# Hybrid attention and SSM block: output-store scheduling in the SSM and attention streams, PSUM layout of the SSM Toeplitz matrices, and the reciprocal square root of both norms

A Trainium2 kernel in Tile, reviewed for correctness before it was run.

## The reference

~~~python
import math
import jax, jax.numpy as jnp
from jax import lax
import numpy as np
D_MODEL = 1024
BATCH = 1
SEQ = 2048
DEPTH = 1
ATTN_HEADS = 8
KV_HEADS = 2
Q_PER_KV = ATTN_HEADS // KV_HEADS
HEAD_DIM = 64
D_ATTN = ATTN_HEADS * HEAD_DIM
D_KV = KV_HEADS * HEAD_DIM
WINDOW = 128
BLOCK = 128
NUM_BUCKETS = 32
MAX_DISTANCE = 128
D_SSM = 512
SSM_GROUP = 16
N_SSM_GROUPS = D_SSM // SSM_GROUP
SSM_STATE = 64
N_DIRS = 2
N_BRANCHES = 2
EPS = 1e-6
NEG_INF = -1e30
D_IN = D_ATTN + 2 * D_KV + D_ATTN + 2 * D_SSM + N_BRANCHES * D_MODEL
SPLITS = (D_ATTN,
          D_ATTN + D_KV,
          D_ATTN + 2 * D_KV,
          2 * D_ATTN + 2 * D_KV,
          2 * D_ATTN + 2 * D_KV + D_SSM,
          2 * D_ATTN + 2 * D_KV + 2 * D_SSM)
kernel_name = "hybrid_gated_swa_s5_block"
def rms_norm(x, g):
    x32 = x.astype(jnp.float32)
    y = x32 * lax.rsqrt(jnp.mean(x32 * x32, axis=-1, keepdims=True) + EPS)
    return (y * g.astype(jnp.float32)).astype(x.dtype)
def t5_bucket(rel):
    half = NUM_BUCKETS // 2
    ret = (rel > 0).astype(jnp.int32) * half
    n = jnp.abs(rel)
    max_exact = half // 2
    nf = jnp.maximum(n, 1).astype(jnp.float32)
    large = max_exact + (jnp.log(nf / max_exact) / math.log(MAX_DISTANCE / max_exact)
                         * (half - max_exact)).astype(jnp.int32)
    large = jnp.minimum(large, half - 1)
    return ret + jnp.where(n < max_exact, n, large)
def band_windows(t, nb):
    b = t.shape[0]
    tp = jnp.pad(t, ((0, 0), (BLOCK, BLOCK), (0, 0), (0, 0)))
    tb = tp.reshape(b, nb + 2, BLOCK, KV_HEADS, HEAD_DIM)
    return jnp.concatenate([tb[:, :-2], tb[:, 1:-1], tb[:, 2:]], axis=2)
def windowed_gqa(q, k, v, sink, rel_table):
    b, s, _ = q.shape
    nb = s // BLOCK
    q = q.reshape(b, nb, BLOCK, KV_HEADS, Q_PER_KV, HEAD_DIM)
    kw = band_windows(k.reshape(b, s, KV_HEADS, HEAD_DIM), nb)
    vw = band_windows(v.reshape(b, s, KV_HEADS, HEAD_DIM), nb)
    scores = jnp.einsum('bnqhgd,bnkhd->bnhgqk', q, kw).astype(jnp.float32) * (HEAD_DIM ** -0.5)
    rel = (jnp.arange(3 * BLOCK)[None, :] - BLOCK) - jnp.arange(BLOCK)[:, None]
    bias = rel_table.astype(jnp.float32)[t5_bucket(rel)]
    bias = jnp.transpose(bias, (2, 0, 1)).reshape(KV_HEADS, Q_PER_KV, BLOCK, 3 * BLOCK)
    kpos = jnp.arange(nb)[:, None] * BLOCK - BLOCK + jnp.arange(3 * BLOCK)[None, :]
    valid = (jnp.abs(rel) <= WINDOW)[None] & ((kpos >= 0) & (kpos < s))[:, None, :]
    scores = jnp.where(valid[None, :, None, None], scores + bias, NEG_INF)
    sk = sink.astype(jnp.float32).reshape(KV_HEADS, Q_PER_KV)[None, None, :, :, None, None]
    m = jnp.maximum(scores.max(axis=-1, keepdims=True), sk)
    p = jnp.exp(scores - m)
    probs = p / (p.sum(axis=-1, keepdims=True) + jnp.exp(sk - m))
    o = jnp.einsum('bnhgqk,bnkhd->bnqhgd', probs.astype(v.dtype), vw)
    return o.reshape(b, s, D_ATTN)
def _scan_op(e1, e2):
    a1, b1 = e1
    a2, b2 = e2
    return a1 * a2, a2 * b1 + b2
def s5_bidirectional(u, a_re, a_im, log_dt, b_re, b_im, c_re, c_im, d_skip):
    bsz, s, _ = u.shape
    f32 = jnp.float32
    ut = jnp.swapaxes(u.astype(f32).reshape(bsz, s, N_SSM_GROUPS, SSM_GROUP), 0, 1)
    y = ut * d_skip.astype(f32).reshape(N_SSM_GROUPS, SSM_GROUP)
    for d in range(N_DIRS):
        lam = lax.complex(a_re[d].astype(f32), a_im[d].astype(f32))
        dt = jnp.exp(log_dt[d].astype(f32))[:, None]
        a_bar = jnp.exp(lam * dt)
        coef = (a_bar - 1.0) / lam
        b_bar = lax.complex(b_re[d].astype(f32), b_im[d].astype(f32)) * coef[..., None]
        bu = lax.complex(jnp.einsum('sbgc,gpc->sbgp', ut, jnp.real(b_bar)),
                         jnp.einsum('sbgc,gpc->sbgp', ut, jnp.imag(b_bar)))
        a_el = jnp.broadcast_to(a_bar[None, None], (s, 1, N_SSM_GROUPS, SSM_STATE))
        _, xs = lax.associative_scan(_scan_op, (a_el, bu), reverse=(d == 1), axis=0)
        y = y + jnp.einsum('sbgp,gcp->sbgc', jnp.real(xs), c_re[d].astype(f32)) \
              - jnp.einsum('sbgp,gcp->sbgc', jnp.imag(xs), c_im[d].astype(f32))
    return jnp.swapaxes(y, 0, 1).reshape(bsz, s, D_SSM)
def setup_inputs(seed: int = 0) -> dict:
    key = jax.random.key(seed)
    ks = jax.random.split(key, 24)
    nrm = lambda k, shape, scale: jax.random.normal(k, shape, jnp.float32) * scale
    L, G, P, C = DEPTH, N_SSM_GROUPS, SSM_STATE, SSM_GROUP
    a_im_init = math.pi * jnp.arange(P, dtype=jnp.float32)
    return {
        "x": nrm(ks[0], (BATCH, SEQ, D_MODEL), 1.0),
        "norm_gain": 1.0 + nrm(ks[1], (L, D_MODEL), 0.02),
        "w_in": nrm(ks[2], (L, D_MODEL, D_IN), D_MODEL ** -0.5),
        "b_gate": nrm(ks[3], (L, N_BRANCHES * D_MODEL), 0.02),
        "attn_sink": nrm(ks[4], (L, ATTN_HEADS), 0.5),
        "rel_bias_table": nrm(ks[5], (NUM_BUCKETS, ATTN_HEADS), 0.5),
        "ssm_a_re": -0.5 + nrm(ks[6], (L, N_DIRS, G, P), 0.01),
        "ssm_a_im": a_im_init + nrm(ks[7], (L, N_DIRS, G, P), 0.01),
        "ssm_log_dt": jax.random.uniform(ks[8], (L, N_DIRS, G), jnp.float32,
                                         math.log(1e-3), math.log(1e-1)),
        "ssm_b_re": nrm(ks[9], (L, N_DIRS, G, P, C), (2 * C) ** -0.5),
        "ssm_b_im": nrm(ks[10], (L, N_DIRS, G, P, C), (2 * C) ** -0.5),
        "ssm_c_re": nrm(ks[11], (L, N_DIRS, G, C, P), (2 * P) ** -0.5),
        "ssm_c_im": nrm(ks[12], (L, N_DIRS, G, C, P), (2 * P) ** -0.5),
        "ssm_d": nrm(ks[13], (L, D_SSM), 1.0),
        "w_glu": nrm(ks[14], (L, D_SSM, D_SSM), D_SSM ** -0.5),
        "b_glu": nrm(ks[15], (L, D_SSM), 0.02),
        "w_branch_attn": nrm(ks[16], (L, D_ATTN, D_MODEL), D_ATTN ** -0.5),
        "w_branch_ssm": nrm(ks[17], (L, D_SSM, D_MODEL), D_SSM ** -0.5),
        "w_out": nrm(ks[18], (L, D_MODEL, D_MODEL), D_MODEL ** -0.5),
        "final_norm_gain": 1.0 + nrm(ks[19], (D_MODEL,), 0.02),
    }
def reference(x, norm_gain, w_in, b_gate, attn_sink, rel_bias_table, ssm_a_re, ssm_a_im,
              ssm_log_dt, ssm_b_re, ssm_b_im, ssm_c_re, ssm_c_im, ssm_d, w_glu, b_glu,
              w_branch_attn, w_branch_ssm, w_out, final_norm_gain):
    for l in range(DEPTH):
        h = rms_norm(x, norm_gain[l])
        proj = jnp.einsum('bsd,de->bse', h, w_in[l])
        q, k, v, z_attn, u_ssm, z_ssm, g = jnp.split(proj, SPLITS, axis=-1)
        g_attn, g_ssm = jnp.split(g + b_gate[l], N_BRANCHES, axis=-1)
        attn = windowed_gqa(q, k, v, attn_sink[l], rel_bias_table) * jax.nn.silu(z_attn)
        y = s5_bidirectional(u_ssm, ssm_a_re[l], ssm_a_im[l], ssm_log_dt[l], ssm_b_re[l],
                             ssm_b_im[l], ssm_c_re[l], ssm_c_im[l], ssm_d[l]).astype(x.dtype)
        y = jax.nn.gelu(y)
        y = y * jax.nn.sigmoid(jnp.einsum('bsc,ce->bse', y, w_glu[l]) + b_glu[l])
        ssm = y * jax.nn.silu(z_ssm)
        merged = jax.nn.sigmoid(g_attn) * jnp.einsum('bsc,cd->bsd', attn, w_branch_attn[l]) \
               + jax.nn.sigmoid(g_ssm) * jnp.einsum('bsc,cd->bsd', ssm, w_branch_ssm[l])
        x = x + jnp.einsum('bsd,de->bse', merged, w_out[l])
    return rms_norm(x, final_norm_gain)
_drawn_inputs = setup_inputs
def setup_inputs(seed=0):
    import zlib
    import numpy as np
    out = dict(_drawn_inputs(seed))
    spreads = {}
    factors = {'norm_gain': 8.0,
     'b_gate': 21.74,
     'attn_sink': 8.0,
     'rel_bias_table': 3.25,
     'ssm_a_re': 64.0,
     'ssm_a_im': 46.2,
     'ssm_log_dt': 46.528,
     'ssm_b_re': 64.0,
     'ssm_b_im': 64.0,
     'ssm_c_re': 64.0,
     'ssm_c_im': 63.936,
     'b_glu': 40.097,
     'final_norm_gain': 8.044}
    for name, (base, spread) in spreads.items():
        noise = np.random.default_rng([zlib.crc32(name.encode()), seed]).standard_normal(out[name].shape)
        drawn = base * np.exp(spread * noise) if base else spread * noise
        out[name] = __import__('jax').numpy.asarray(drawn.astype(out[name].dtype))
    for name, factor in factors.items():
        out[name] = (out[name] * factor).astype(out[name].dtype)
    return out
~~~

## The kernel before

This version deadlocked:

~~~text
DeadlockException: Deadlock detected!
Tile za_6749 (needed by I-6750, InstDMACopy from kernel.py::575) is waiting for a slot of tag 'za' (without tag= or offset=, a tile's tag is its name) of pool 'ap' (bufs=2); all of that tag's slots are held by za_6467, za_6608.
Tile ob_6849 (needed by I-6851, InstTensorTensor from kernel.py::638) is waiting for a slot of tag 'ob' (without tag= or offset=, a tile's tag is its name) of pool 'ap' (bufs=2); all of that tag's slots are held by ob_6600, ob_6707.
If the tiles on a line above must be live at the same time, raise bufs= for their tag or give some of them another tag.
  line 861, in kernel: with _tile.TileContext(nc) as tc:
~~~

Parts that the change does not touch are left out, as marked.

~~~python
from contextlib import ExitStack
import concourse.bass as bass
import concourse.tile as tile
from concourse import mybir
from concourse._compat import with_exitstack
F32 = mybir.dt.float32
F32R = mybir.dt.float32r
I32 = mybir.dt.int32
BF16 = mybir.dt.bfloat16
AF = mybir.ActivationFunctionType
ALU = mybir.AluOpType
AX = mybir.AxisListType
PSUM = bass.MemoryType.PSUM
DRAM = bass.MemoryType.DRAM
S = 2048
D = 1024
KD = 8
BLK = 512
NBLK = 4
COL_Q, COL_K, COL_V, COL_ZA, COL_U, COL_ZS, COL_G = 0, 512, 640, 768, 1280, 1792, 2304
G, P, C, T = 32, 64, 16, 8
M = S // T
GB = 4
@with_exitstack
def kernel_body(
# ... lines 26 to 31 left out
    out,
    dbg=None,
):
    nc = tc.nc
    V, A, Q, PE = nc.vector, nc.scalar, nc.gpsimd, nc.tensor
# ... lines 37 to 39 left out
    dram = ctx.enter_context(tc.tile_pool(name="dram", bufs=1, space=DRAM))
    def scratch(name, shape):
        if dbg and name in dbg:
            return dbg[name]
        return dram.tile(shape, F32, name=name)
# ... lines 45 to 51 left out
    gS = scratch("gS", [2048, S])
    aS = scratch("aS", [512, S])
    sS = scratch("sS", [512, S])
    bS = scratch("bS", [8, 512])
    hS = dram.tile([2, 2, 128, KD, BLK], F32R, name="hS")
    const = ctx.enter_context(tc.tile_pool(name="const", bufs=1))
    wp = ctx.enter_context(tc.tile_pool(name="wp", bufs=1))
    h_pool = ctx.enter_context(ExitStack())
    stg = h_pool.enter_context(tc.tile_pool(name="stg", bufs=4))
    ps = ctx.enter_context(tc.tile_pool(name="ps", bufs=1, space=PSUM))
    PSB = {"pj": 3, "s1": 2, "s2": 2, "s3": 1}
    def bank(tag):
        return ps.tile([128, 512], F32, tag=tag, name=tag, bufs=PSB[tag])
    stores = []
    def store(dst, src):
        stores.append((2, dst, src))
    def flush(all_=False):
        keep = []
        for n, d, s in stores:
            if n <= 0 or all_:
                nc.sync.dma_start(out=d, in_=s)
            else:
                keep.append((n - 1, d, s))
        stores[:] = keep
    sides = []
# ... lines 77 to 88 left out
    def add_side(gen, rate):
        sd = {"gen": gen, "rate": rate, "budget": 0.0, "done": False}
        sides.append(sd)
        return sd
    def drain(sd):
# ... lines 94 to 96 left out
    def load_w(key, src, kt, cols, tag="raw", bufs=2):
        r = wp.tile([128, KD, 128], F32, tag=tag, name="raw", bufs=bufs)
# ... lines 99 to 101 left out
    def split_w(key, kt, cols, tag="w", bufs=3):
        r = wraw.pop(key)
        res = []
        for nm in ("h", "l"):
            t = wp.tile([128, KD, 128], F32R, tag=tag + nm, name=tag + nm, bufs=bufs)
            res.append(t.rearrange("p k c -> p (k c)")[:, 0:kt * cols].rearrange("p (k c) -> p k c", k=kt))
        A.activation(res[0], r, AF.Copy)
        Q.tensor_tensor(res[1], r, res[0].bitcast(F32), ALU.subtract)
        return res
    def mm3(pt, w, r, kt, start=True, stop=True):
        for k in range(kt):
            PE.matmul(pt, w[0][:, k], r[0][:, k], start=start and k == 0, stop=False)
            PE.matmul(pt, w[0][:, k], r[1][:, k], start=False, stop=False)
            PE.matmul(pt, w[1][:, k], r[0][:, k], start=False, stop=stop and k == kt - 1)
    ident = const.tile([128, 128], F32, name="ident")
    nc.sync.dma_start(out=ident, in_=c_ident)
    ngain = const.tile([128, KD], F32, name="ngain")
    nc.sync.dma_start(out=ngain, in_=norm_gain[0].rearrange("(k p) -> p k", p=128))
    hp = h_pool.enter_context(tc.tile_pool(name="hp", bufs=2))
    hblk = {}
    xt = {}
    def load_x(pool, b):
        for i in range(4):
            t = pool.tile([128, D], F32, tag="x", name="x", bufs=6)
            nc.sync.dma_start(out=t, in_=x[b * BLK + i * 128:b * BLK + (i + 1) * 128, :])
            xt[b, i] = t
    def make_h(pool, b):
        ss = pool.tile([128, 4], F32, tag="ss", name="ss", bufs=2)
        for i in range(4):
            junk = pool.tile([128, D], BF16, tag="junk", name="junk", bufs=2)
            A.activation(junk, xt[b, i], AF.Square, accum_out=ss[:, i:i + 1])
        rs = pool.tile([128, 4], F32, tag="rs", name="rs", bufs=2)
        V.tensor_scalar(rs, ss, 1.0 / D, 1e-6, ALU.mult, ALU.add)
        V.tensor_scalar(rs, rs, -0.5, None, ALU.pow)
        for i in range(4):
            V.tensor_scalar_mul(xt[b, i], xt[b, i], rs[:, i:i + 1])
        yield
        hh = hp.tile([128, KD, BLK], F32R, tag="hh", name="hh")
        hl = hp.tile([128, KD, BLK], F32R, tag="hl", name="hl")
        hblk[b] = (hh, hl)
        for k in range(KD):
            pt = bank("s1")
            for i in range(4):
                PE.transpose(pt[:, i * 128:(i + 1) * 128], xt[b, i][:, k * 128:(k + 1) * 128], ident)
            A.activation(hh[:, k], pt, AF.Copy, scale=ngain[:, k:k + 1])
            V.scalar_tensor_tensor(hl[:, k], pt, ngain[:, k:k + 1], hh[:, k].bitcast(F32), ALU.mult, ALU.subtract)
            if k % 2 == 1:
                yield
        for i in range(4):
            xt.pop((b, i))
    bg2 = const.tile([128, 16], F32, name="bg2")
    nc.sync.dma_start(out=bg2, in_=b_gate[0].rearrange("(k p) -> p k", p=128))
    V.tensor_scalar(bg2, bg2, 0.5, None, ALU.mult)
    def proj(kind, e, b, w):
        pt = bank("pj")
        mm3(pt, w, hblk[b], KD)
        tok = slice(b * BLK, (b + 1) * BLK)
        st = stg.tile([128, BLK], F32, tag="st", name="st")
        row = slice(e * 128, (e + 1) * 128)
        if kind == "u":
            sv = st.rearrange("p (j m) -> p j m", j=T)
            A.activation(sv, pt.rearrange("p (m j) -> p j m", j=T), AF.Copy)
            store(uS[row, :, b * 64:(b + 1) * 64], sv)
        elif kind == "k":
            A.activation(st, pt, AF.Copy)
            store(kS[:, tok], st)
        elif kind == "v":
            A.activation(st, pt, AF.Copy)
            p2 = bank("s1")
            for i in range(4):
                PE.transpose(p2[:, i * 128:(i + 1) * 128], st[:, i * 128:(i + 1) * 128], ident)
            s2 = stg.tile([128, BLK], F32, tag="st", name="st")
            A.activation(s2, p2, AF.Copy)
            store(vS[tok, :].rearrange("(a p) c -> p a c", p=128), s2.rearrange("p (a c) -> p a c", a=4))
        elif kind == "q":
            A.activation(st, pt, AF.Copy, scale=0.125)
            store(qS[row, tok], st)
        elif kind in ("za", "zs"):
            th = stg.tile([128, BLK], F32, tag="th", name="th", bufs=2)
            A.activation(th, pt, AF.Tanh, scale=0.5)
            V.scalar_tensor_tensor(st, th, 1.0, pt, ALU.add, ALU.mult)
            store((zaS if kind == "za" else zsS)[row, tok], st)
        else:
            A.activation(st, pt, AF.Tanh, scale=0.5, bias=bg2[:, e:e + 1])
            store(gS[row, tok], st)
        tick(5.2)
    BASE = {"q": COL_Q, "k": COL_K, "v": COL_V, "za": COL_ZA, "u": COL_U, "zs": COL_ZS, "g": COL_G}
# ... lines 189 to 192 left out
    prm = prm_pool.enter_context(tc.tile_pool(name="prm", bufs=1))
    pw_re = prm.tile([128, G, T + 1], F32, name="pw_re")
    pw_im = prm.tile([128, G, T + 1], F32, name="pw_im")
    wi_re = prm.tile([128, G, T], F32, name="wi_re")
    wi_im = prm.tile([128, G, T], F32, name="wi_im")
    wo_re = prm.tile([128, G, T], F32, name="wo_re")
    wo_im = prm.tile([128, G, T], F32, name="wo_im")
    NLEV = 8
    lv_re = prm.tile([128, G, NLEV], F32, name="lv_re")
    lv_im = prm.tile([128, G, NLEV], F32, name="lv_im")
    lv_ni = prm.tile([128, G, NLEV], F32, name="lv_ni")
    lv_sw = prm.tile([128, G, 2, NLEV], F32, name="lv_sw")
    bb_re = prm.tile([128, G, C], F32, name="bb_re")
    bb_im = prm.tile([128, G, C], F32, name="bb_im")
    cc_re = prm.tile([128, G, C], F32, name="cc_re")
    cc_im = prm.tile([128, G, C], F32, name="cc_im")
    dd = prm.tile([C, G], F32, name="dd")
    def ssm_params(pool):
        n_ = [0]
        def sm(shape=(128, G), dt=F32):
            n_[0] += 1
            return pool.tile(list(shape), dt, name=f"sm{n_[0]}")
# ... lines 215 to 219 left out
        for d in range(2):
            V.tensor_copy(raw[:, 2, d * 64:(d + 1) * 64], dt2[:, d:d + 1].to_broadcast([32, 64]))
        for src, dst in ((ssm_b_re, bb_re), (ssm_b_im, bb_im)):
            for d in range(2):
                nc.sync.dma_start(out=dst[d * 64:(d + 1) * 64], in_=src[0, d].rearrange("g p c -> p g c"))
        craw = {}
        for i, src in enumerate((ssm_c_re, ssm_c_im)):
            craw[i] = sm((128, 4, 128))
            for d in range(2):
# ... lines 229 to 234 left out
        yield 0.5
        pt = bank("s2")
        for i in range(3):
            PE.transpose(pt[:, i * 32:(i + 1) * 32], raw[:, i], ident[0:32, 0:32])
        PE.transpose(pt[0:C, 96:128], draw, ident[0:32, 0:32])
        re, im, ld = sm(), sm(), sm()
        V.tensor_copy(re, pt[:, 0:32])
        V.tensor_copy(im, pt[:, 32:64])
        V.tensor_copy(ld, pt[:, 64:96])
        V.tensor_copy(dd, pt[0:C, 96:128])
        for i, dst in enumerate((cc_re, cc_im)):
            pt = bank("s2")
            for a in range(4):
                PE.transpose(pt[:, a * 128:(a + 1) * 128], craw[i][:, a], ident)
            A.activation(dst.rearrange("p g c -> p (g c)"), pt, AF.Copy)
        yield 1.5
        def tt(o, a, b, op):
            V.tensor_tensor(o, a, b, op)
            return o
        def ts(o, a, s1, s2, o1, o2):
            if s2 is None:
                V.tensor_scalar(o, a, s1, None, o1)
            else:
                V.tensor_scalar(o, a, s1, s2, o1, o2)
            return o
        def stt(o, a, s, b, o1, o2):
            V.scalar_tensor_tensor(o, a, s, b, o1, o2)
            return o
        MAGIC = 12582912.0
        def rnd(a, mul):
            o = ts(sm(), a, mul, MAGIC, ALU.mult, ALU.add)
            return ts(o, o, MAGIC, None, ALU.subtract, None)
        def horner(z, cs):
            o = ts(sm(), z, cs[0], cs[1], ALU.mult, ALU.add)
            for c_ in cs[2:]:
                tt(o, o, z, ALU.mult)
                ts(o, o, c_, None, ALU.add, None)
            return o
        def exp_parts(a):
# ... lines 274 to 281 left out
            ts(n, n, 127.0, 0.0, ALU.add, ALU.max)
            ts(n, n, 8388608.0, None, ALU.mult, None)
            ni = sm(dt=I32)
            V.tensor_copy(ni, n)
# ... lines 286 to 302 left out
        tt(par, par, par, ALU.mult)
        sgm1 = ts(sm(), par, -2.0, None, ALU.mult, None)
        sg = ts(sm(), par, -2.0, 1.0, ALU.mult, ALU.add)
        z = tt(sm(), r, r, ALU.mult)
# ... lines 307 to 314 left out
        tt(cm, cm, sgm1, ALU.add)
        cs = ts(sm(), cm, 1.0, None, ALU.add, None)
        yield 5
        ar = tt(pw_re[:, :, 1], ex, cs, ALU.mult)
# ... lines 319 to 354 left out
        for i in range(1, NLEV):
            a = (lv_re[:, :, i - 1], lv_im[:, :, i - 1])
            cmul(lv_re[:, :, i], lv_im[:, :, i], a, a)
        ts(lv_ni, lv_im, -1.0, None, ALU.mult, None)
        V.tensor_copy(lv_sw[:, :, 0], lv_ni)
        V.tensor_copy(lv_sw[:, :, 1], lv_im)
        f, b_ = slice(0, 64), slice(64, 128)
        for dst_i, dst_o, src in ((wi_re, wo_re, pw_re), (wi_im, wo_im, pw_im)):
            V.tensor_copy(dst_i[f], src[f, :, T - 1::-1])
            V.tensor_copy(dst_i[b_], src[b_, :, 0:T])
            V.tensor_copy(dst_o[f], src[f, :, 1:T + 1])
            V.tensor_copy(dst_o[b_], src[b_, :, T:0:-1])
        yield 8
        tb = [sm((128, G, C)) for _ in range(4)]
        crb = cr.unsqueeze(2).to_broadcast([128, G, C])
        cib = ci.unsqueeze(2).to_broadcast([128, G, C])
        tt(tb[0], bb_re, crb, ALU.mult)
        tt(tb[1], bb_im, cib, ALU.mult)
        tt(tb[2], bb_re, cib, ALU.mult)
        tt(tb[3], bb_im, crb, ALU.mult)
        tt(bb_re, tb[0], tb[1], ALU.subtract)
        tt(bb_im, tb[2], tb[3], ALU.add)
        yield 4
    def ssm(pool):
        f, b_ = slice(0, 64), slice(64, 128)
        st = {}
        def prep(i):
            g0 = i * GB
            gs = slice(g0, g0 + GB)
            U = pool.tile([128, GB, M], F32, tag="U", name="U", bufs=2)
            src = uS[g0 * C:(g0 + GB) * C].rearrange("(g c) j m -> c g j m", c=C)
            for j in range(T):
                nc.sync.dma_start(out=U[j * C:(j + 1) * C], in_=src[:, :, j])
            sh = [128, GB, T, C]
            def bc(t, wide):
                return t[:, gs].unsqueeze(3 if wide else 2).to_broadcast(sh)
            tmp = [pool.tile(sh, F32, tag=f"t{n}", name=f"t{n}") for n in range(2)]
            wt = [pool.tile(sh, F32, tag=f"wt{n}", name=f"wt{n}") for n in range(2)]
            wo = [pool.tile(sh, F32, tag=f"wo{n}", name=f"wo{n}", bufs=2) for n in range(2)]
            wir, wii, wor, woi = bc(wi_re, 1), bc(wi_im, 1), bc(wo_re, 1), bc(wo_im, 1)
            bre, bim, cre, cim = bc(bb_re, 0), bc(bb_im, 0), bc(cc_re, 0), bc(cc_im, 0)
            for (o, a, b, c, d, op) in (
                (wt[0], wir, bre, wii, bim, ALU.subtract),
                (wt[1], wir, bim, wii, bre, ALU.add),
                (wo[0], wor, cre, woi, cim, ALU.subtract),
                (wo[1], wor, cim, woi, cre, ALU.add),
            ):
                Q.tensor_tensor(tmp[0], a, b, ALU.mult)
                Q.tensor_tensor(tmp[1], c, d, ALU.mult)
                Q.tensor_tensor(o, tmp[0], tmp[1], op)
            A.activation(wo[1], wo[1], AF.Copy, scale=-1.0)
            ncc = pool.tile([128, GB, C], F32, tag="ncc", name="ncc", bufs=2)
            A.activation(ncc, cc_im[:, gs], AF.Copy, scale=-1.0)
            st[i] = dict(U=U, wt=wt, wo=wo, ncc=ncc)
        def mats(i):
            g0 = i * GB
            s = st[i]
            wt, wo = s["wt"], s["wo"]
            W = pool.tile([128, 2, GB, 128], F32, tag="W", name="W", bufs=2)
            for n in range(2):
                pt = bank("s2")
                for g in range(GB):
                    PE.transpose(pt[:, g * 128:(g + 1) * 128], wt[n][:, g].rearrange("p j c -> p (j c)"), ident)
                A.activation(W[:, n].rearrange("p g c -> p (g c)"), pt, AF.Copy)
            s["W"] = W
            yield 2
            Z = pool.tile([C, GB, 15 * C], F32, tag="Z", name="Z")
            for g2 in range(0, GB, 2):
                pt = bank("s2")
                for g in (g2, g2 + 1):
                    o0 = (g - g2) * 256
                    for n, (bt, ct) in enumerate(((bb_re, cc_re[:, g0 + g]), (bb_im, s["ncc"][:, g]))):
                        fl = wo[n][:, g].rearrange("p j c -> p (j c)")
                        kw = dict(start=n == 0, stop=n == 1)
                        PE.matmul(pt[0:C, o0:o0 + 112], bt[b_, g0 + g], fl[b_, 16:128], **kw)
                        PE.matmul(pt[0:C, o0 + 112:o0 + 128], bt[:, g0 + g], ct, **kw)
                        PE.matmul(pt[0:C, o0 + 128:o0 + 240], bt[f, g0 + g], fl[f, 0:112], **kw)
                V.tensor_copy(Z[:, g2:g2 + 2], pt[0:C].rearrange("p (a b) -> p a b", a=2)[:, :, 0:240])
                yield 2
            dg = pool.tile([C, GB, C], F32, tag="dg", name="dg")
            V.tensor_tensor(
                dg,
                ident[0:C, 0:C].unsqueeze(1).to_broadcast([C, GB, C]),
                dd[:, g0:g0 + GB].unsqueeze(2).to_broadcast([C, GB, C]),
                ALU.mult,
            )
            V.tensor_tensor(Z[:, :, 112:128], Z[:, :, 112:128], dg, ALU.add)
            Mt = pool.tile([128, GB, 128], F32, tag="M", name="M", bufs=2)
# ... lines 443 to 446 left out
        def inject(i):
            s = st[i]
            X = pool.tile([128, GB, 2, M + 2], F32, tag="X", name="X", bufs=2)
            s["X"] = X
            V.memset(X[:, :, :, 0:1], 0.0)
            for g in range(GB):
                pt = bank("s1").rearrange("p (r m) -> p r m", r=2)
                for n in range(2):
                    PE.matmul(pt[:, n], s["W"][:, n, g], s["U"][:, g], start=True, stop=True)
                A.activation(X[f, g, :, 1:M + 1], pt[f], AF.Copy)
                V.tensor_copy(X[b_, g, :, 1:M + 1], pt[b_, :, ::-1])
                yield 1.2
        def scan(i):
            g0 = i * GB
            X = st[i]["X"]
            def fma(dst, src, lev, n):
                if n > 32:
                    for g in range(GB):
                        d, s_ = X[:, g, :, dst], X[:, g, :, src]
                        re = lv_re[:, g0 + g, lev:lev + 1]
                        im = lv_im[:, g0 + g, lev:lev + 1]
                        ni = lv_ni[:, g0 + g, lev:lev + 1]
                        V.scalar_tensor_tensor(d, s_, re, d, ALU.mult, ALU.add)
                        V.scalar_tensor_tensor(d[:, 0], s_[:, 1], ni, d[:, 0], ALU.mult, ALU.add)
                        V.scalar_tensor_tensor(d[:, 1], s_[:, 0], im, d[:, 1], ALU.mult, ALU.add)
                else:
                    sh = [128, GB, 2, n]
                    t = pool.tile([128, GB, 2, 32], F32, tag="ft", name="ft", bufs=2)[:, :, :, 0:n]
                    u = pool.tile([128, GB, 2, 32], F32, tag="fu", name="fu", bufs=2)[:, :, :, 0:n]
                    d, s_ = X[:, :, :, dst], X[:, :, :, src]
                    re = lv_re[:, g0:g0 + GB, lev:lev + 1].unsqueeze(2).to_broadcast(sh)
                    sw = lv_sw[:, g0:g0 + GB, :, lev:lev + 1].to_broadcast(sh)
                    V.tensor_tensor(t, s_, re, ALU.mult)
                    V.tensor_tensor(u, s_[:, :, ::-1], sw, ALU.mult)
# ... lines 481 to 492 left out
        def emit(i):
            s = st[i]
            X = s["X"]
            H = pool.tile([128, GB, 2, M], F32, tag="H", name="H")
            A.activation(H[f], X[f, :, :, 0:M], AF.Copy)
            A.activation(H[b_], X[b_, :, :, M - 1::-1], AF.Copy)
            yield 2
            Y = pool.tile([128, GB, M], F32, tag="Y", name="Y")
            for g2 in range(0, GB, 2):
                pt = bank("s1")
                for g in (g2, g2 + 1):
                    o = pt[:, (g - g2) * M:(g - g2 + 1) * M]
                    PE.matmul(o, s["M"][:, g], s["U"][:, g], start=True, stop=False)
                    for n in range(2):
                        PE.matmul(o, s["wo"][n][:, g].rearrange("p j c -> p (j c)"), H[:, g, n], start=False, stop=n == 1)
                A.activation(Y[:, g2:g2 + 2].rearrange("p g m -> p (g m)"), pt, AF.Copy)
                yield 2.5
            dst = yS[i * GB * C:(i + 1) * GB * C].rearrange("(g c) j m -> c g j m", c=C)
            for j in range(T):
                store(dst[:, :, j], Y[j * C:(j + 1) * C])
            st.pop(i)
            yield 0.3
        NB = G // GB
        prep(0)
        yield 5
        yield from mats(0)
        yield from inject(0)
        for i in range(NB):
            if i + 1 < NB:
# ... lines 522 to 527 left out
    def attention(pool, order):
        bias = pool.tile([128, 8, 384], F32, name="bias", tag="bias", bufs=1)
        bv = pool.tile([8, 512], F32, tag="qr", name="bv", bufs=2)
        oh = pool.tile([32, 512], F32, tag="qs", name="oh", bufs=2)
        tab = pool.tile([32, 8], F32, tag="tab", name="tab", bufs=1)
        mk = pool.tile([8, 512], F32, tag="up", name="mk", bufs=1)
# ... lines 534 to 536 left out
        nsk = pool.tile([128, 8], F32, tag="nsk", name="nsk", bufs=1)
        sk = pool.tile([128, 8], F32, tag="sk", name="sk", bufs=1)
        nc.sync.dma_start(out=sk, in_=attn_sink.partition_broadcast(128))
        V.tensor_scalar(nsk, sk, -1.0, None, ALU.mult)
        pt = bank("s1")
        PE.matmul(pt[0:8], tab, oh, start=True, stop=True)
        V.tensor_tensor(bv, pt[0:8], mk, ALU.add)
        nc.sync.dma_start(out=bS, in_=bv)
# ... lines 545 to 548 left out
        kst = pool.tile([128, 2, 2, S], F32R, tag="kst", name="kst", bufs=1)
        vst = pool.tile([128, S // 128, 2, 128], F32R, tag="vst", name="vst", bufs=1)
        for n in range(7, -1, -1):
            tok = slice(n * 256, (n + 1) * 256)
            kr = pool.tile([128, 2, 256], F32, tag="qr", name="kr", bufs=2)
# ... lines 554 to 558 left out
            Q.tensor_tensor(ka[64:128], kr[64:128], ka[64:128].bitcast(F32), ALU.subtract)
            Q.tensor_tensor(kb[0:64], kr[0:64], kb[0:64].bitcast(F32), ALU.subtract)
            vr = pool.tile([128, 2, 2, 64], F32, tag="ob", name="vr", bufs=2)
            nc.sync.dma_start(out=vr, in_=vS[tok].rearrange("(a p) (h c) -> p a h c", p=128, h=2))
            vh = vst[:, n * 2:(n + 1) * 2, :, 0:64]
            A.activation(vh, vr, AF.Copy)
            Q.tensor_tensor(vst[:, n * 2:(n + 1) * 2, :, 64:128], vr, vh.bitcast(F32), ALU.subtract)
            yield 2
        st = {}
        def load(u):
            n, kv = u
            qr = pool.tile([128, 4, 128], F32, tag="qr", name="qr", bufs=2)
            src = qS[kv * 256:(kv + 1) * 256, n * 128:(n + 1) * 128].rearrange("(h p) t -> p h t", p=64)
            for half in range(2):
                nc.sync.dma_start(out=qr[half * 64:(half + 1) * 64], in_=src)
            za = pool.tile([128, 2, 128], F32, tag="za", name="za", bufs=2)
            nc.sync.dma_start(
                out=za, in_=zaS[kv * 256:(kv + 1) * 256, n * 128:(n + 1) * 128].rearrange("(h p) t -> p h t", p=128)
            )
            st[u] = dict(qr=qr, za=za)
        def scores(u):
            n, kv = u
            s = st[u]
            qs = pool.tile([128, 4, 128], F32R, tag="qs", name="qs", bufs=2)
# ... lines 583 to 588 left out
            p = pool.tile([128, 4, 384], F32, tag="p", name="p", bufs=2)
            sml = pool.tile([128, 8, 4], F32, tag="sml", name="sml", bufs=3)
            mx, nm, es, den, rec = (sml[:, i] for i in range(5))
            s["p"], s["rec"] = p, rec
            hh = slice(kv * 4, kv * 4 + 4)
            for h in range(4):
                pt = bank("s1")
                for r in range(2):
                    PE.matmul(pt[:, 0:w], qs[:, h], kst[:, r, kv, k0 * 128:k1 * 128], start=r == 0, stop=r == 1)
                V.tensor_tensor_reduce(
                    out=p[:, h, 0:w], in0=pt[:, 0:w], in1=bias[:, kv * 4 + h, c0:c0 + w], scale=1.0, scalar=0.0,
                    op0=ALU.add, op1=ALU.max, accum_out=mx[:, h:h + 1],
                )
# ... lines 602 to 613 left out
        def values(u):
            n, kv = u
            s = st.pop(u)
            k0, k1 = s["k"]
            pts = []
            po = bank("s3")
            for kb in range(k0, k1):
                pt = bank("s2")
                for h in range(4):
                    PE.transpose(pt[:, h * 128:(h + 1) * 128], s["p"][:, h, (kb - k0) * 128:(kb - k0 + 1) * 128], ident)
                ph = pool.tile([128, 512], F32R, tag="ph", name="ph", bufs=3)
                pl = pool.tile([128, 512], F32R, tag="pl", name="pl", bufs=3)
                A.activation(ph, pt, AF.Copy)
                V.tensor_tensor(pl, pt, ph.bitcast(F32), ALU.subtract)
                pts.append((ph, pl))
                yield 1.0
            for i, (ph, pl) in enumerate(pts):
                for r, t in enumerate((ph, pl)):
                    PE.matmul(po, vst[:, k0 + i, kv], t, start=i == 0 and r == 0, stop=i == len(pts) - 1 and r == 1)
            up = pool.tile([64, 4, 128], F32, tag="up", name="up", bufs=1)
            ob = pool.tile([128, 2, 128], F32, tag="ob", name="ob", bufs=2)
            A.activation(up, po[64:128].rearrange("p (h t) -> p h t", h=4), AF.Copy)
            pv = po[0:64].rearrange("p (h t) -> p h t", h=4)
            for par in range(2):
                V.tensor_tensor(ob[par * 64:(par + 1) * 64], pv[:, par::2], up[:, par::2], ALU.add)
            V.scalar_tensor_tensor(ob, ob, 0.5, s["za"], ALU.mult, ALU.mult)
            store(
                aS[kv * 256:(kv + 1) * 256, n * 128:(n + 1) * 128].rearrange("(h p) t -> p h t", p=128), ob
            )
            yield 1.5
        load(order[0])
        load(order[1])
        yield from scores(order[0])
        for i, u in enumerate(order):
            if i + 2 < len(order):
                load(order[i + 2])
            if i + 1 < len(order):
                yield from scores(order[i + 1])
            yield from values(u)
    with tc.manual_schedule():
        s1 = ExitStack()
        xp = s1.enter_context(tc.tile_pool(name="xp", bufs=1))
        wI = s1.enter_context(tc.tile_pool(name="wI", bufs=1))
        load_x(xp, 0)
        wlist = [("u", 0), ("u", 1), ("u", 2), ("u", 3), ("k", 0), ("v", 0)]
        wt = {}
        def wprep1(key):
            load_w(key, wcols(*key), KD, 128)
            if len(wt) < 3:
                wt[key] = split_w(key, KD, 128)
                return
            r = wraw.pop(key)
            th = wI.tile([128, KD, 128], F32R, name=f"wh{key[0]}{key[1]}")
            tl = wI.tile([128, KD, 128], F32R, name=f"wl{key[0]}{key[1]}")
# ... lines 668 to 674 left out
        spool = s1.enter_context(tc.tile_pool(name="spool", bufs=1))
        pr = add_side(ssm_params(spool), 0.4)
        for b in range(NBLK):
# ... lines 678 to 683 left out
            gen = make_h(xp, b + 1) if b + 1 < NBLK else iter(())
            for i, key in enumerate(wlist):
                if b == 0 and i + 2 < len(wlist):
                    wprep1(wlist[i + 2])
                proj(key[0], key[1], b, wt[key])
                if not (b == 1 and i == 0):
                    next(gen, None)
            for _ in gen:
                pass
        drain(pr)
        flush(True)
        s1.close()
        order = [(n, kv) for n in list(range(8, 16)) + list(range(7, -1, -1)) for kv in range(2)]
        def chain():
            with tc.tile_pool(name="sp", bufs=1) as sp:
                yield from ssm(sp)
            flush(True)
        def chain2():
            prm_pool.close()
            with tc.tile_pool(name="ap", bufs=1) as ap:
                yield from attention(ap, order)
            flush(True)
        def run_half(tiles, blks):
            load_w(tiles[0], wcols(*tiles[0]), KD, 128)
            nxt = split_w(tiles[0], KD, 128)
            if len(tiles) > 1:
                load_w(tiles[1], wcols(*tiles[1]), KD, 128)
            for i, key in enumerate(tiles):
                w = nxt
                if i + 1 < len(tiles):
# ... lines 714 to 723 left out
        for b in range(2):
            hh = hp.tile([128, KD, BLK], F32R, tag="hh", name="hh")
            hl = hp.tile([128, KD, BLK], F32R, tag="hl", name="hl")
# ... lines 727 to 736 left out
        fp = ctx.enter_context(tc.tile_pool(name="fp", bufs=1))
        wo = fp.tile([128, 2, KD, D], F32R, name="wo")
        for k in range(KD):
            load_w(("o", k), w_out[0, k * 128:(k + 1) * 128, :], 1, D)
            r = wraw.pop(("o", k))[:, 0]
            A.activation(wo[:, 0, k], r, AF.Copy)
            Q.tensor_tensor(wo[:, 1, k], r, wo[:, 0, k].bitcast(F32), ALU.subtract)
        fg = fp.tile([128, D], F32, name="fg")
        nc.sync.dma_start(out=fg, in_=final_norm_gain.partition_broadcast(128))
        bgl = fp.tile([128, 4], F32, name="bgl")
        nc.sync.dma_start(out=bgl, in_=b_glu[0].rearrange("(k p) -> p k", p=128))
        V.tensor_scalar(bgl, bgl, 0.5, None, ALU.mult)
        GC = 0.7978845608028654
        for b in range(NBLK):
            tok = slice(b * BLK, (b + 1) * BLK)
            g2 = fp.tile([128, 4, BLK], F32, tag="g2", name="g2")
            gh = fp.tile([128, 4, BLK], F32R, tag="gh", name="gh")
            gl = fp.tile([128, 4, BLK], F32R, tag="gl", name="gl")
            for e in range(4):
                yt = fp.tile([128, T, 64], F32, tag="yt", name="yt", bufs=2)
                nc.sync.dma_start(out=yt, in_=yS[e * 128:(e + 1) * 128, :, b * 64:(b + 1) * 64])
                yv = yt.rearrange("p j m -> p m j")
                ta = fp.tile([128, BLK], F32, tag="ta", name="ta", bufs=2)
                tb = fp.tile([128, BLK], F32, tag="tb", name="tb", bufs=2)
# ... lines 761 to 765 left out
                A.activation(tb, tb, AF.Tanh, scale=GC)
                V.scalar_tensor_tensor(g2[:, e].rearrange("p (m j) -> p m j", j=T), tbv, 1.0, yv, ALU.add, ALU.mult)
                A.activation(gh[:, e], g2[:, e], AF.Copy)
                V.tensor_tensor(gl[:, e], g2[:, e], gh[:, e].bitcast(F32), ALU.subtract)
            sh = fp.tile([128, 4, BLK], F32R, tag="sh", name="sh")
            sl = fp.tile([128, 4, BLK], F32R, tag="sl", name="sl")
            for e in range(4):
                load_w(("gl", e), w_glu[0, :, e * 128:(e + 1) * 128], 4, 128)
                w = split_w(("gl", e), 4, 128)
                pt = bank("pj")
                mm3(pt, w, (gh, gl), 4)
                ta = fp.tile([128, BLK], F32, tag="ta", name="ta", bufs=2)
                zs = fp.tile([128, BLK], F32, tag="zs", name="zs", bufs=2)
                nc.sync.dma_start(out=zs, in_=zsS[e * 128:(e + 1) * 128, tok])
                A.activation(ta, pt, AF.Tanh, scale=0.25, bias=bgl[:, e:e + 1])
                V.scalar_tensor_tensor(ta, ta, 1.0, g2[:, e], ALU.add, ALU.mult)
                V.tensor_tensor(ta, ta, zs, ALU.mult)
                A.activation(sh[:, e], ta, AF.Copy, scale=0.125)
                V.scalar_tensor_tensor(sl[:, e], ta, 0.125, sh[:, e].bitcast(F32), ALU.mult, ALU.subtract)
            ah = fp.tile([128, 4, BLK], F32R, tag="gh", name="ah")
            al = fp.tile([128, 4, BLK], F32R, tag="gl", name="al")
            for e in range(4):
                ta = fp.tile([128, BLK], F32, tag="zs", name="ar", bufs=2)
                nc.sync.dma_start(out=ta, in_=aS[e * 128:(e + 1) * 128, tok])
                A.activation(ah[:, e], ta, AF.Copy)
                V.tensor_tensor(al[:, e], ta, ah[:, e].bitcast(F32), ALU.subtract)
            mh = fp.tile([128, KD, BLK], F32R, tag="mh", name="mh")
            ml = fp.tile([128, KD, BLK], F32R, tag="ml", name="ml")
            for e in range(KD):
                res = []
                for n, (wsrc, act, tg) in enumerate(((w_branch_attn, (ah, al), "pj"), (w_branch_ssm, (sh, sl), "s1"))):
                    load_w((n, e), wsrc[0, :, e * 128:(e + 1) * 128], 4, 128)
                    w = split_w((n, e), 4, 128)
                    gt = fp.tile([128, BLK], F32, tag=f"gt{n}", name="gt", bufs=2)
                    nc.sync.dma_start(out=gt, in_=gS[n * D + e * 128:n * D + (e + 1) * 128, tok])
                    pt = bank(tg)
                    mm3(pt, w, act, 4)
                    V.scalar_tensor_tensor(gt, gt, 1.0, pt, ALU.add, ALU.mult)
                    res.append(gt)
                V.tensor_tensor(res[0], res[0], res[1], ALU.add)
                A.activation(mh[:, e], res[0], AF.Copy, scale=0.5)
                V.scalar_tensor_tensor(ml[:, e], res[0], 0.5, mh[:, e].bitcast(F32), ALU.mult, ALU.subtract)
            for t in range(4):
                r0 = b * BLK + t * 128
                xr = fp.tile([128, D], F32, tag="xr", name="xr", bufs=2)
                nc.sync.dma_start(out=xr, in_=x[r0:r0 + 128, :])
                for n in range(2):
                    pt = bank("s2")
                    cs = slice(n * 512, (n + 1) * 512)
                    for k in range(KD):
                        ts_ = slice(t * 128, (t + 1) * 128)
                        PE.matmul(pt, mh[:, k, ts_], wo[:, 0, k, cs], start=k == 0, stop=False)
                        PE.matmul(pt, mh[:, k, ts_], wo[:, 1, k, cs], start=False, stop=False)
                        PE.matmul(pt, ml[:, k, ts_], wo[:, 0, k, cs], start=False, stop=k == KD - 1)
                    V.tensor_tensor(xr[:, cs], xr[:, cs], pt, ALU.add)
                sm = fp.tile([128, 2], F32, tag="sm", name="sm", bufs=2)
                jk = fp.tile([128, D], BF16, tag="jk", name="jk", bufs=1)
                A.activation(jk, xr, AF.Square, accum_out=sm[:, 0:1])
                V.tensor_scalar(sm[:, 1:2], sm[:, 0:1], 1.0 / D, 1e-6, ALU.mult, ALU.add)
                V.tensor_scalar(sm[:, 1:2], sm[:, 1:2], -0.5, None, ALU.pow)
                V.scalar_tensor_tensor(xr, xr, sm[:, 1:2], fg, ALU.mult, ALU.mult)
                nc.sync.dma_start(out=out[r0:r0 + 128, :], in_=xr)
                flush()
_INS = ['x', 'norm_gain', 'w_in', 'b_gate', 'attn_sink', 'rel_bias_table', 'ssm_a_re', 'ssm_a_im',
        'ssm_log_dt', 'ssm_b_re', 'ssm_b_im', 'ssm_c_re', 'ssm_c_im', 'ssm_d', 'w_glu', 'b_glu',
        'w_branch_attn', 'w_branch_ssm', 'w_out', 'final_norm_gain']
_OUTS = [((1, 2048, 1024), 'float32')]
def _consts():
    import numpy as _np
# ... lines 835 to 846 left out
def kernel(**inputs):
# ... lines 848 to 854 left out
    for name, a in [(n, _np.ascontiguousarray(inputs[n])) for n in _INS] + _consts():
        arrays[f"in_{name}_dram"] = a
        args.append(nc.dram_tensor(f"in_{name}_dram", a.shape, _mybir.dt.from_np(a.dtype), kind="ExternalInput").ap())
    for i, (shape, dtype) in enumerate(_OUTS):
        dt = _mybir.dt.from_np(_np.dtype(dtype))
        args.append(nc.dram_tensor(f"out_{i}_dram", shape, dt, kind="ExternalOutput").ap())
# ... lines 861 to 866 left out
~~~

## The change

The edit breaks the slot cycle between the `za` prefetch and the `ob` output tiles by holding at most one attention store back and issuing it on the sync queue before the next `ob` is taken. SSM outputs are stored at once from the scalar queue instead of through the deferred list. The Toeplitz kernel matrices are built in two PSUM banks, one per direction, so that each accumulation group finishes before another starts in its bank. The `-0.5` power of both norms moves to GpSimd as a tensor-tensor operation against a constant tile.

~~~diff
--- before.py
+++ after.py
@@ -114,8 +114,10 @@
             PE.matmul(pt, w[0][:, k], r[1][:, k], start=False, stop=False)
             PE.matmul(pt, w[1][:, k], r[0][:, k], start=False, stop=stop and k == kt - 1)
     ident = const.tile([128, 128], F32, name="ident")
     nc.sync.dma_start(out=ident, in_=c_ident)
+    mhalf = const.tile([128, 4], F32, name="mhalf")
+    V.memset(mhalf, -0.5)
     ngain = const.tile([128, KD], F32, name="ngain")
     nc.sync.dma_start(out=ngain, in_=norm_gain[0].rearrange("(k p) -> p k", p=128))
     hp = h_pool.enter_context(tc.tile_pool(name="hp", bufs=2))
     hblk = {}
@@ -131,9 +133,9 @@
             junk = pool.tile([128, D], BF16, tag="junk", name="junk", bufs=2)
             A.activation(junk, xt[b, i], AF.Square, accum_out=ss[:, i:i + 1])
         rs = pool.tile([128, 4], F32, tag="rs", name="rs", bufs=2)
         V.tensor_scalar(rs, ss, 1.0 / D, 1e-6, ALU.mult, ALU.add)
-        V.tensor_scalar(rs, rs, -0.5, None, ALU.pow)
+        Q.tensor_tensor(rs, rs, mhalf, ALU.pow)
         for i in range(4):
             V.tensor_scalar_mul(xt[b, i], xt[b, i], rs[:, i:i + 1])
         yield
         hh = hp.tile([128, KD, BLK], F32R, tag="hh", name="hh")
@@ -418,20 +420,29 @@
                 A.activation(W[:, n].rearrange("p g c -> p (g c)"), pt, AF.Copy)
             s["W"] = W
             yield 2
             Z = pool.tile([C, GB, 15 * C], F32, tag="Z", name="Z")
-            for g2 in range(0, GB, 2):
-                pt = bank("s2")
-                for g in (g2, g2 + 1):
-                    o0 = (g - g2) * 256
-                    for n, (bt, ct) in enumerate(((bb_re, cc_re[:, g0 + g]), (bb_im, s["ncc"][:, g]))):
-                        fl = wo[n][:, g].rearrange("p j c -> p (j c)")
-                        kw = dict(start=n == 0, stop=n == 1)
-                        PE.matmul(pt[0:C, o0:o0 + 112], bt[b_, g0 + g], fl[b_, 16:128], **kw)
-                        PE.matmul(pt[0:C, o0 + 112:o0 + 128], bt[:, g0 + g], ct, **kw)
-                        PE.matmul(pt[0:C, o0 + 128:o0 + 240], bt[f, g0 + g], fl[f, 0:112], **kw)
-                V.tensor_copy(Z[:, g2:g2 + 2], pt[0:C].rearrange("p (a b) -> p a b", a=2)[:, :, 0:240])
-                yield 2
+            pf, pb = bank("s2"), bank("s2")
+            for g in range(GB):
+                o0 = g * 128
+                bt = (bb_re[:, g0 + g], bb_im[:, g0 + g])
+                ct = (cc_re[:, g0 + g], s["ncc"][:, g])
+                fl = [wo[n][:, g].rearrange("p j c -> p (j c)") for n in range(2)]
+                for n in range(2):
+                    kw = dict(start=n == 0, stop=n == 1)
+                    PE.matmul(pf[0:C, o0 + 16:o0 + 128], bt[n][f], fl[n][f, 0:112], **kw)
+                    PE.matmul(pb[0:C, o0:o0 + 112], bt[n][b_], fl[n][b_, 16:128], **kw)
+                if g % 2 == 1:
+                    yield 1
+            for g in range(GB):
+                o0 = g * 128
+                bt = (bb_re[:, g0 + g], bb_im[:, g0 + g])
+                ct = (cc_re[:, g0 + g], s["ncc"][:, g])
+                for n in range(2):
+                    PE.matmul(pf[0:C, o0:o0 + 16], bt[n], ct[n], start=n == 0, stop=n == 1)
+            V.tensor_copy(Z[:, :, 0:112], pb[0:C].rearrange("p (g c) -> p g c", g=GB)[:, :, 0:112])
+            V.tensor_copy(Z[:, :, 112:240], pf[0:C].rearrange("p (g c) -> p g c", g=GB))
+            yield 2
             dg = pool.tile([C, GB, C], F32, tag="dg", name="dg")
             V.tensor_tensor(
                 dg,
                 ident[0:C, 0:C].unsqueeze(1).to_broadcast([C, GB, C]),
@@ -508,9 +519,9 @@
                 A.activation(Y[:, g2:g2 + 2].rearrange("p g m -> p (g m)"), pt, AF.Copy)
                 yield 2.5
             dst = yS[i * GB * C:(i + 1) * GB * C].rearrange("(g c) j m -> c g j m", c=C)
             for j in range(T):
-                store(dst[:, :, j], Y[j * C:(j + 1) * C])
+                A.dma_start(out=dst[:, :, j], in_=Y[j * C:(j + 1) * C])
             st.pop(i)
             yield 0.3
         NB = G // GB
         prep(0)
@@ -564,8 +575,9 @@
             A.activation(vh, vr, AF.Copy)
             Q.tensor_tensor(vst[:, n * 2:(n + 1) * 2, :, 64:128], vr, vh.bitcast(F32), ALU.subtract)
             yield 2
         st = {}
+        late = []
         def load(u):
             n, kv = u
             qr = pool.tile([128, 4, 128], F32, tag="qr", name="qr", bufs=2)
             src = qS[kv * 256:(kv + 1) * 256, n * 128:(n + 1) * 128].rearrange("(h p) t -> p h t", p=64)
@@ -629,18 +641,19 @@
                 yield 1.0
             for i, (ph, pl) in enumerate(pts):
                 for r, t in enumerate((ph, pl)):
                     PE.matmul(po, vst[:, k0 + i, kv], t, start=i == 0 and r == 0, stop=i == len(pts) - 1 and r == 1)
+            if late:
+                d_, o_ = late.pop()
+                nc.sync.dma_start(out=d_, in_=o_)
             up = pool.tile([64, 4, 128], F32, tag="up", name="up", bufs=1)
             ob = pool.tile([128, 2, 128], F32, tag="ob", name="ob", bufs=2)
             A.activation(up, po[64:128].rearrange("p (h t) -> p h t", h=4), AF.Copy)
             pv = po[0:64].rearrange("p (h t) -> p h t", h=4)
             for par in range(2):
                 V.tensor_tensor(ob[par * 64:(par + 1) * 64], pv[:, par::2], up[:, par::2], ALU.add)
             V.scalar_tensor_tensor(ob, ob, 0.5, s["za"], ALU.mult, ALU.mult)
-            store(
-                aS[kv * 256:(kv + 1) * 256, n * 128:(n + 1) * 128].rearrange("(h p) t -> p h t", p=128), ob
-            )
+            late.append((aS[kv * 256:(kv + 1) * 256, n * 128:(n + 1) * 128].rearrange("(h p) t -> p h t", p=128), ob))
             yield 1.5
         load(order[0])
         load(order[1])
         yield from scores(order[0])
@@ -649,8 +662,10 @@
                 load(order[i + 2])
             if i + 1 < len(order):
                 yield from scores(order[i + 1])
             yield from values(u)
+        d_, o_ = late.pop()
+        nc.sync.dma_start(out=d_, in_=o_)
     with tc.manual_schedule():
         s1 = ExitStack()
         xp = s1.enter_context(tc.tile_pool(name="xp", bufs=1))
         wI = s1.enter_context(tc.tile_pool(name="wI", bufs=1))
@@ -821,9 +836,9 @@
                 sm = fp.tile([128, 2], F32, tag="sm", name="sm", bufs=2)
                 jk = fp.tile([128, D], BF16, tag="jk", name="jk", bufs=1)
                 A.activation(jk, xr, AF.Square, accum_out=sm[:, 0:1])
                 V.tensor_scalar(sm[:, 1:2], sm[:, 0:1], 1.0 / D, 1e-6, ALU.mult, ALU.add)
-                V.tensor_scalar(sm[:, 1:2], sm[:, 1:2], -0.5, None, ALU.pow)
+                Q.tensor_tensor(sm[:, 1:2], sm[:, 1:2], mhalf[:, 0:1], ALU.pow)
                 V.scalar_tensor_tensor(xr, xr, sm[:, 1:2], fg, ALU.mult, ALU.mult)
                 nc.sync.dma_start(out=out[r0:r0 + 128, :], in_=xr)
                 flush()
 _INS = ['x', 'norm_gain', 'w_in', 'b_gate', 'attn_sink', 'rel_bias_table', 'ssm_a_re', 'ssm_a_im',
~~~

## The check

The check is the build for the chip, then a run in the instruction-level simulator with its race detector on. The run must end, and the outputs must be finite and agree with the reference within bounds. The ways it can end:

A. it passes
B. a data race: two accesses to the same memory (SBUF, PSUM or DRAM) that nothing orders, a PSUM bank conflict among them
C. a semaphore race: a wait that different increments can meet, or an increment or clear that is not ordered with a wait and can change what the wait sees
D. deadlock or hang: instructions wait on each other for ever, whether the build finds the cycle, the simulator stops, or the run times out
E. NaN or inf turns up in an output or on the way
F. wrong values: finite, but they differ from the reference by more than the check allows
G. a read of memory that was never written or still holds another tile's data, or an access out of bounds
H. the build refuses the kernel: no space, an operand or instruction that the hardware rules do not allow, or a check of the builder such as low-precision accumulation
I. the chip stops the program with an error

## The review, before the run

**Slots in attention (the old deadlock).** `load(order[i + 2])` is emitted before `values(u)` of unit i, and `za` has two slots. The sync queue therefore stands at za(i+2) until the final `V.scalar_tensor_tensor(ob, ob, 0.5, s["za"], ...)` of unit i. That operation needs the `ob` slot of unit i-2. The store of ob(i-2) is now issued by `late.pop()` in values(i-1), which precedes load(i+2) on sync. It sits behind za(i+1), which needs only unit i-1's final operation, and that takes the slot of ob(i-3). The induction closes. `late` never holds more than one entry, and the pop after the loop empties it before pool `ap` closes.

**Main-stream DMAs behind the blocked za load.** A weight load or an `st` store emitted in that window must not be needed before unit i's final operation.
- The old message gives numbers. `za` ids are 141 apart, and za-to-ob distances are 133, 99 and 100.
- A unit is about 71 ids from za to ob. A projection is about 28, or 34 with the weight split and load. The windows then hold two, one and one projections, with unit cost under two ticks.
- A weight stall needs load, two projections and the next split in one window, which is three projections.
- The `st` ring (4 slots, store emitted on the third flush) also needs three if `flush` runs ahead of the side generators. The two-projection window got through, which fits that order.

This is the place that deserves the least trust, because the tick code and rates are not shown. If attention were already running when `run_half` starts, its back-to-back `load_w` and `split_w` would hang.

**Toeplitz banks.** `pf, pb = bank("s2"), bank("s2")` uses both s2 slots. The earlier W transposes are evacuated by `A.activation` before them, and the SSM stream has no other visible s2 user.
- The old code opened three groups in one bank. Each `start` cleared the bits of the whole bank over the written quadrant, so the n=1 matmuls of earlier groups overwrote.
- Now pf runs n=0 then n=1 for one column range with no other start in pf between them, and pb likewise. The 16-column centre groups come after. The Trainium skill's PSUM page states this clearing rule.
- Row tiles 0–63 and 64–127 now write different banks.
- pf is written on columns o0 to o0+127 and read whole. pb is written on 112 columns per group and read only there. `Z` receives 0:112 from pb and 112:240 from pf, the same layout as before. No unwritten read.

**SSM stores.** `A.dma_start(out=dst[:, :, j], in_=Y[...])` runs eight times per batch, after the writes of `Y`. The next write of the single `Y` slot comes later in program order, so there is no forward wait.

**Power on GpSimd.** `rs`, `sm[:, 1:2]` and `mhalf` are float32 in SBUF with matching shapes. `mhalf` is set by `V.memset` before first use. The base is mean square plus 1e-6, so it is positive. The waits V to Q to V follow program order. Whether the builder accepts `ALU.pow` in a GpSimd tensor-tensor cannot be read from the pages.

**Space.** Constants, weights, staging and h tiles take about 111,200 bytes per partition, and `ap` about 100,800. That is about 212,030 of about 212,800. `mhalf` adds 16 bytes before padding, so it is tight but fits. The last phase is about 211,600 if `h_pool` is closed first. PSUM uses 3+2+2+1 = 8 banks.

**Numerics.** The scaled `ssm_log_dt` lies between about -321 and -107, so dt underflows to zero and the SSM reduces to the skip term. Attention and projections use high and low float32r parts throughout. `tanh` forms of silu and sigmoid carry consistent factors 0.5 and 0.125.

**Not visible.** The skewed bias read from `bS`, the `hS` transfers and the softmax tail are left out. A fault there could show in simulation, which the previous build never reached.

Chances: A 0.56, B 0.05, C 0.01, D 0.12, E 0.02, F 0.09, G 0.03, H 0.11, I 0.01.
Forecast: A

## The result

The version passed the check.

## Why

**Attention stores.** The old message fixes the order. In code order the tiles run za_6467, ob_6600, za_6608, ob_6707, za_6749, ob_6849. Since `load(order[i + 2])` is emitted before `values(u)`, za_6467 and ob_6849 belong to one unit i, za_6749 is two units ahead, and ob_6600 is unit i-2.

za_6749's DMA waited for unit i's last operation, the one that reads `s["za"]`. That operation needed ob_6849, which needed the slot of ob_6600. For the cycle to close, the store of ob_6600 must have stood behind za_6749 on the sync queue. `store` holds an entry back over two calls of `flush`, which fits. The message does not print where the store stood.

Now `values` issues `late.pop()` before it takes its own `ob`. The store of ob(i-2) leaves in values(i-1), ahead of load(i+2) on sync. It stands behind load(i+1), which needs nothing later than unit i-1's last operation, and that uses the slot of ob(i-3). Each wait points to an earlier unit. With two entries held in `late`, the store of ob(i-2) would leave in values(i), behind load(i+2), and the same cycle would close (not run).

**Pool ends.** `chain` and `chain2` call `flush(True)` after their `with` block. The pop after the attention loop and `A.dma_start(out=dst[:, :, j], ...)` put these stores inside the pools. The old form could read `Y` or `ob` after the pool was closed; no run shows what that would have done.

**Toeplitz banks.** The old loop started three column ranges of one bank with n=0 before any n=1. By the Trainium skill's PSUM page, each start clears the bank's bits over the written quadrant, so the n=1 matmuls of the first two ranges would overwrite. Now only pb's matmul stands between the two pf matmuls of a group, and the centre pairs run afterwards. Columns also match: `Z[:, :, 112:240]` takes the centre from pf 0:16 and the forward part from 16:128. Leaving the centre loop out would leave 16 columns per group unwritten by this tile; the W transposes had filled those s2 banks before, so the simulator would refuse the read (not run).

**Power.** `mhalf` is set once by `V.memset`. Its [128, 4] shape fits `rs`, and `mhalf[:, 0:1]` fits `sm[:, 1:2]`. The base is a mean square plus 1e-6, so it is positive. The pass shows that the builder and the simulator accept `ALU.pow` there.

**Not settled.**
- With the printed inputs, `ssm_log_dt` lies between about -321 and -107, so dt is zero in float32 and the scaled B matrices should be zero. Every product in pf and pb is then zero. The pass shows that the columns were written, but it does not test the values.
- The old kernel stopped at the deadlock. No run shows that the old Toeplitz code or the old `V.tensor_scalar(..., ALU.pow)` would have failed the check.
- The margin of the weight loads and `st` stores queued behind a blocked `za` load depends on rates that are left out; the pass shows only that it suffices at this size.

## On a chip

The Trainium skill's PSUM page says that TensorE writes from different row tiles into one bank and quadrant at once raise an error or give wrong sums; by the code, the 64-row forward and backward matmuls now go to different banks, but no chip run confirms it. How exact `ALU.pow` is on GpSimd, and whether the chip runs it in this form, rests on nothing shown.

## The review in hindsight

The forecast was right. The deciding step was the induction over units: "The store of ob(i-2) is now issued by `late.pop()` in values(i-1), which precedes load(i+2) on sync." It followed one queue in emission order and showed that each wait points backward, which settles the `za` and `ob` cycle without any rates.

There is one real flaw. The review wrote that dt "underflows to zero and the SSM reduces to the skip term" but did not connect this with its bank analysis. The same fact means that an overwritten Toeplitz product would be zero too and would not show in the outputs. The risk of F from that part was therefore lower than the analysis suggests.

The count of projections per window rested on instruction ids and an estimate of code that is left out. The pass agrees with it but does not prove the count. The chance kept for H over `ALU.pow` on GpSimd was reasonable, since nothing printed settled it beforehand.

## What to carry to other kernels

When a store is held back on an in-order queue that also carries prefetches, write out the queue's order and check that the store which frees a slot stands before any prefetch that waits for the slot's next user. Held-back stores should be counted against the tag's `bufs`, and the last one issued before the pool closes. In PSUM, finish one accumulation group before starting another in the same bank and quadrant, or give them separate banks; check as well that matmuls of different row tiles do not write one bank and quadrant at the same time. Before taking a pass as proof of the numbers, check that the test inputs do not reduce the changed part to zeros.
